# A change to a kernel

A Trainium2 kernel in raw Bass. Each change is traced through the code before it is run; then its result is given, and at the end why.

## The inputs

From the reference program:

~~~python
D_MODEL = 1024
BATCH = 1
SEQ = 128
DEPTH = 1
DEC_BATCH = 1
DEC_SEQ = 1024
PAST_LEN = 128
GRID_W = 64
ML_HEADS = 4
ML_DK = 128
ML_DV = 128
ML_WIDTH = ML_HEADS * ML_DV
HG_HEADS = 4
HG_DK = 128
HG_DV = 128
HG_WIDTH = HG_HEADS * HG_DV
AT_HEADS = 8
AT_KV_HEADS = 2
AT_GROUP = AT_HEADS // AT_KV_HEADS
AT_HD = 64
AT_WIDTH = AT_HEADS * AT_HD
N_BRANCH = 3
BRANCH_W = ML_WIDTH
FFN_HIDDEN = -(-8 * D_MODEL // (3 * 256)) * 256
CHUNK = 64
Q_BLOCK = 128
ROPE_THETA = 10000.0
EPS = 1e-6
IN_SIZES = (ML_HEADS * ML_DK, ML_HEADS * ML_DK, ML_WIDTH, ML_WIDTH, 2 * 2 * ML_HEADS,
            HG_HEADS * HG_DK, 2 * HG_HEADS * HG_DK, HG_WIDTH, HG_WIDTH,
            AT_HEADS * AT_HD, AT_KV_HEADS * AT_HD, AT_KV_HEADS * AT_HD, N_BRANCH * D_MODEL)
IN_COLS = 2 * ML_HEADS * ML_DK + 2 * ML_WIDTH + 4 * ML_HEADS + 3 * HG_HEADS * HG_DK + 2 * HG_WIDTH + (AT_HEADS + 2 * AT_KV_HEADS) * AT_HD + N_BRANCH * D_MODEL
~~~

The reference program's inputs, by name, type and shape:

~~~text
x_prompt: float32 [1, 128, 1024]
x_sample: float32 [1, 1024, 1024]
c: float32 [1, 1024]
cache_k: float32 [1, 1, 128, 2, 64]
cache_v: float32 [1, 1, 128, 2, 64]
state_ml_C: float32 [1, 1, 2, 4, 128, 128]
state_ml_n: float32 [1, 1, 2, 4, 128]
state_ml_m: float32 [1, 1, 2, 4]
state_hg_S: float32 [1, 1, 2, 4, 128, 128]
c_ctx: float32 [1024]
w_ada: float32 [1, 1024, 6144]
b_ada: float32 [1, 6144]
norm1_g: float32 [1, 1024]
norm2_g: float32 [1, 1024]
w_in: float32 [1, 1024, 8464]
ml_gate_b: float32 [1, 2, 2, 4]
ml_norm_g: float32 [1, 512]
hg_lb_logits: float32 [1, 2, 512]
hg_norm_g: float32 [1, 512]
q_norm_g: float32 [1, 64]
k_norm_g: float32 [1, 64]
w_branch: float32 [1, 3, 512, 1024]
w_out: float32 [1, 1024, 1024]
w_ffn_in: float32 [1, 1024, 5632]
w_ffn_out: float32 [1, 2816, 1024]
final_g: float32 [1024]
~~~

## The kernel

This version passes the check below. Parts that the changes do not touch are left out, as marked.

~~~python
from contextlib import ExitStack
import concourse.bass as bass
import numpy as np
from concourse import mybir
F32 = mybir.dt.float32
F32R = mybir.dt.float32r
I32 = mybir.dt.int32
BF16 = mybir.dt.bfloat16
ALU = mybir.AluOpType
ACT = mybir.ActivationFunctionType
AX = mybir.AxisListType
P = 128
D = 1024
KD = D // P
CTX, LAT = 128, 1024
T = CTX + LAT
NT = T // P
TH = T // 3
HEADS = 4
DK = 128
AH, KV, HD = 8, 2, 64
# ... lines 22 to 28 left out
UNIT = KD * HALF
NTB = 5
TLAST = 2 * P + 16
TW = NTB * 512 + TLAST
NFQ, NBG = 10, 12
GR = 32 + 4
# ... lines 35 to 37 left out
def three_passes(pe, out, lhs, rhs, first, last):
    for n, (a, b) in enumerate(HL):
        mm = pe.matmul(out, lhs[a], rhs[b], start=first and n == 0, stop=last and n == 2)
    return mm
# ... lines 42 to 52 left out
    def sb(self, name, shape, dt=F32):
        return self.stack.enter_context(self.nc.sbuf_tensor(f"{self.tag}_{name}", shape, dt))
    def sem(self, name):
        handle = self.nc.alloc_semaphore(f"{self.tag}_{name}")
        self.sems.append(handle)
        return handle
# ... lines 59 to 62 left out
        self.eng, self.sem, self.n = eng, sem, 0
# ... lines 64 to 79 left out
        mm = pe.matmul(g.ps[r, bank, :], g.sc[:, k, :], w[:, k, :], start=k < 4, stop=k >= KD - 4)
# ... lines 81 to 83 left out
        mm = pe.matmul(cols[:, 8 * b + 2 * t:8 * b + 2 * t + 2], row[:, t * P:t * P + P], g.sel[:], start=True, stop=True)
# ... lines 85 to 93 left out
def front(nc, g):
    io, ps = g.io, g.ps
    WL = 2 * P
    WK = WL + 16
    NR = 2
    GROUPS = ((0, 1), (1, 4), (5, 4))
    with Phase(nc, "prj") as ph:
# ... lines 101 to 107 left out
        raw = [ph.sb(f"raw{i}", [P, UNIT]) for i in range(NR)]
# ... lines 109 to 140 left out
        TB = NTB + 1
        NB = TB + NFQ
# ... lines 143 to 175 left out
            def put(n, x):
                for d in range(2):
                    sp.dma_start(g.gate_dram[:, 2 * n + d, :], x[32 * d:32 * d + HEADS, :]).then_inc(gout, 16)
# ... lines 179 to 450 left out
        def _(v):
# ... lines 452 to 483 left out
            def gates():
# ... lines 485 to 508 left out
                u, a, ws, wk, nm = gf, gi, keep, cum, m
                tiles = lambda x: x[:].rearrange("h (n p) -> h n p", p=P)
                wide = lambda x: x[:].unsqueeze(2).broadcast_to([GR, NT, P])
# ... lines 512 to 566 left out
class Gates:
    def __init__(self, g, ph, first, count, banks):
        self.g, self.first, self.count, self.banks = g, first, count, banks
        self.raw = [ph.sb(f"graw{i}", [P, KD, P]) for i in range(2)]
# ... lines 571 to 574 left out
        self.hi, self.lo, self.mm, self.ev = (ph.sem(n) for n in ("ghi", "glo", "gmm", "gev"))
# ... lines 576 to 607 left out
    def put(self, act, u):
        r = (self.first + u // 3) * P
        act.wait_ge(self.ev, u + 1)
        act.dma_start(self.g.bg_dram[r:r + P, u % 3 * TH:u % 3 * TH + TH], self.stage[u % 3][:]).then_inc(self.out[u % 3], 16)
    def store(self, act, n):
        for u in self._next("ACT", n, 3 * self.count):
            j, t = u // 3, u % 3
            act.wait_ge(self.mm, u + 1)
            if j:
                act.wait_ge(self.out[t], 16 * j)
            act.activation(self.stage[t][:], self.g.ps[:, self.banks[u % len(self.banks)], 0:TH], ACT.Copy).then_inc(self.ev, 1)
            if u:
                self.put(act, u - 1)
            if t == 2 and j + 2 < self.count:
                self.high(act, j + 2)
# ... lines 623 to 630 left out
def mlstm(nc, g):
    io, ps = g.io, g.ps
# ... lines 633 to 635 left out
    with Phase(nc, "mls") as ph:
# ... lines 637 to 656 left out
        sem = {n: ph.sem(n) for n in ("const", "r6", "wsl", "mol", "mask", "misc", "cols", "dx", "wsx", "qw", "smm", "pw",
                                      "kt", "kw", "cmm", "st", "omm", "dve", "y", "sq", "ss", "ms", "rstd", "yn", "ytm",
                                      "yte", "yout", "cout")}
# ... lines 660 to 663 left out
        def _(sp):
            gate = lambda h, lo, hi: g.gate_dram[h, lo:hi, :].rearrange("r t -> (r t)")
# ... lines 666 to 849 left out
                    act.wait_ge(sem["yout"], 16 * h)
# ... lines 851 to 853 left out
                act.dma_start(g.y_dram[h * P:h * P + P, :], yt[:]).then_inc(sem["yout"], 16)
# ... lines 855 to 861 left out
            act.wait_ge(sem["yout"], 16 * HEADS)
# ... lines 863 to 944 left out
def hgrn(nc, g):
    io, ps = g.io, g.ps
    LEVELS = 8
    OUT = (4, 5, 6)
    with Phase(nc, "hgr") as ph:
# ... lines 950 to 965 left out
        sem = {n: ph.sem(n) for n in ("const", "mask", "hfl", "gates", "ini", "lmm", "pc", "upd", "far", "diag", "ktm", "kte",
                                      "smm", "dve", "omm", "sq", "ss", "ms", "rstd", "yn", "ytm", "yte", "yout", "cout", "st")}
        gates = Gates(g, ph, 12, 12, (7,))
        block = ph.block()
        def taken(l, d):
# ... lines 971 to 978 left out
                    sp.wait_ge(sem["yout"], 16 * (h - 1))
# ... lines 980 to 1185 left out
                act.dma_start(g.y_dram[(HEADS + h) * P:(HEADS + h) * P + P, :], yt[:]).then_inc(sem["yout"], 16)
# ... lines 1187 to 1194 left out
            act.wait_ge(sem["yout"], 16 * HEADS)
        @block.vector
        def _(v):
# ... lines 1198 to 1206 left out
            def work(h):
# ... lines 1208 to 1212 left out
                def widen(l, d):
# ... lines 1214 to 1220 left out
                    wide = lambda b: t2[:, :, b:b + 1].broadcast_to([P, T // (2 * size), size])
# ... lines 1222 to 1289 left out
def attention(nc, g):
    io, ps = g.io, g.ps
# ... lines 1292 to 1294 left out
    G = AH // KV
    QS = HD ** -0.5
    with Phase(nc, "att") as ph:
# ... lines 1298 to 1316 left out
        qt = [ph.sb(f"qt{i}", [P, G * P], F32R) for i in range(KV)]
        qm = [ph.sb(f"qm{i}", [P, G * P], F32R) for i in range(KV)]
        prc, ptc = ph.sb("prc", [P, AH * P]), ph.sb("ptc", [P, AH * P])
        pt = [ph.sb(f"pt{i}", [P, G * P]) for i in range(3)]
        mx = ph.sb("mx", [P, 2])
        rs = ph.sb("rs", [P, KV, G])
# ... lines 1323 to 1330 stand in the diff
        SHIFTS = range(0, 3)
        use = lambda i, k: 2 + 5 * i + k
        @block.sync
        def _(sp):
            tok = lambda c, w: g.tok_dram[:, c:c + w].rearrange("(t p) v -> p t v", p=P)
            with nc.allow_non_contiguous_dma(reason="rows of 64 values"):
                sp.dma_start(kn[:].rearrange("p t h d -> p t (h d)"), tok(C_AK, KV * HD)).then_inc(sem["load"], 16)
# ... lines 1338 to 1353 stand in the diff
            sp.dma_start(g.outs["k"], kn[:, 0].rearrange("p h d -> p (h d)")).then_inc(sem["kout"], 16)
            sp.dma_start(g.outs["v"], g.tok_dram[0:CTX, C_AV:C_AV + KV * HD]).then_inc(sem["kout"], 16)
            with sp.Fori(0, 7) as i:
# ... lines 1357 to 1362 stand in the diff
            gp.memset(khalf[:], -0.5).then_inc(sem["const"], 1)
# ... lines 1364 to 1387 left out
        def turn_queries(pe, kv, bank):
            for a in range(G):
                mm = pe.transpose(ps[:, bank, a * P:a * P + P], qpart[kv][:, a, 1:H2].bitcast(F32), g.ident[:])
            return mm
        def turn_shifts(pe, kv, bank):
            for a in range(G):
                mm = pe.transpose(ps[0:H1, bank, a * P:a * P + P], qpart[kv][:, a, 0:H1].bitcast(F32), g.ident[:])
# ... lines 1395 to 1400 stand in the diff
                rows = (P, H1)[part]
                for kv in range(KV):
                    for t0, nt in ((0, 4), (4, 4), (8, 2)):
                        if n >= 6:
                            pe.wait_ge(sem["kte"], n - 5)
                        for t in range(nt):
                            mm = pe.transpose(ps[0:rows, n % 6, t * P:t * P + P],
# ... lines 1408 to 1429 stand in the diff
            for c in range(AH):
# ... lines 1431 to 1436 stand in the diff
            def shift_scores(n, kv, a):
                if not (isinstance(n, int) and n + a == 0):
                    pe.wait_ge(sem["mx"], 4 * n + a)
                for c in SHIFTS:
                    mm = pe.matmul(ps[:, c, 0:TH], qt[kv][:, a * P:a * P + P], kt[0][:, kv, c * TH:c * TH + TH],
                                   start=True, stop=True)
                mm.then_inc(sem["s1"], 1)
            def shifts(n, kv, u):
                pe.wait_ge(sem["nm"], 4 * n + 4)
                pe.wait_ge(sem["pte"], u)
                turn_shifts(pe, kv, PT).then_inc(sem["ptm"], 1)
            def scores(n, kv, j):
                pe.wait_ge(sem["ex"], 9 * n + j + 1)
                out, at = ps[:, ST + j % 3, :], slice(j * P, j * P + P)
                pe.matmul(out, kt[0][:, kv, at], qt[kv][:], start=True, stop=False)
                pe.matmul(out, kt[1][0:H1, kv, at], qm[kv][0:H1, :], start=False, stop=True).then_inc(sem["s2"], 1)
            def values(n, kv, j):
                pe.wait_ge(sem["ex"], 9 * n + j + 4)
                if j == 0:
                    pe.wait_ge(sem["on"], n + 1)
# ... lines 1457 to 1460 left out
                mm.then_inc(sem["pv"], 1)
            def output(u, i):
                pe.wait_ge(sem["on"], 2 * i + 1)
                pe.wait_ge(sem["pte"], u)
# ... lines 1465 to 1467 left out
                mm.then_inc(sem["ptm"], 1)
# ... lines 1469 to 1471 left out
                pe.wait_ge(sem["pte"], use(i, 0 if kv == 0 else 3))
                if more:
                    if kv == 0:
                        pe.wait_ge(sem["part"], 2 * i + 2)
                    else:
                        pe.wait_ge(sem["part"], 2 * i + 3)
# ... lines 1478 to 1483 left out
                            pe.wait_ge(sem["pte"], u + 1)
# ... lines 1485 to 1493 left out
            pe.sem_inc(sem["pv"], 3)
# ... lines 1495 to 1504 stand in the diff
            group(7, 0, True)
            group(7, 1, False)
# ... lines 1507 to 1533 stand in the diff
                act.wait_ge(sem["ptm"], u + 1)
                act.activation(qt[kv][:], ps[:, PT, :], ACT.Copy).then_inc(sem["pte"], 1)
            def shifts(u, kv):
                act.wait_ge(sem["ptm"], u + 1)
                act.activation(qm[kv][0:H1, :], ps[0:H1, PT, :], ACT.Copy).then_inc(sem["pte"], 1)
            def output(u, i):
                act.wait_ge(sem["ptm"], u + 1)
                act.wait_ge(sem["yout"], 16 * i + 16)
                act.activation(yt[:].rearrange("p t n -> p (t n)"), ps[:, PT, :], ACT.Copy).then_inc(sem["pte"], 1)
                act.wait_ge(sem["pte"], u + 1)
                act.dma_start(g.y_dram[2 * 4 * P:, bass.ds(i * P, P)].rearrange("(t p) n -> p t n", p=P), yt[:]).then_inc(sem["yout"], 16)
            def group(i, kv, more):
# ... lines 1546 to 1548 left out
                for j in range(NT):
                    act.wait_ge(sem["s2"], 9 * n + j + 1)
                    act.wait_ge(sem["pv"], 9 * n + j + 1)
# ... lines 1552 to 1561 stand in the diff
            group(7, 0, True)
# ... lines 1563 to 1568 stand in the diff
            wide = lambda x, n: x.unsqueeze(2).broadcast_to([P, n, HD])
# ... lines 1570 to 1576 left out
            gq = grow[:, 0, :].rearrange("p (d e) -> p d e", e=2)
# ... lines 1578 to 1583 stand in the diff
            v.sem_inc(sem["kpow"], 2)
# ... lines 1585 to 1607 left out
            def norm_b(n, table):
# ... lines 1609 to 1611 left out
                v.tensor_tensor(qn[:], q[:], wide(qrs[:], AH), ALU.mult).then_inc(sem["qd"], 1)
            def split(kv, done):
# ... lines 1614 to 1619 stand in the diff
            for kv in range(KV):
# ... lines 1621 to 1631 left out
            split(0, sem["part"])
            split(1, sem["part"])
# ... lines 1634 to 1643 left out
            v.sem_inc(sem["on"], 1)
            def shift(n, kv, a):
                v.wait_ge(sem["s1"], 4 * n + a + 1)
                v.tensor_reduce(mx[:, a % 2:a % 2 + 1], ps[:, 0:3, 0:TH], AX.XY, ALU.max).then_inc(sem["mx"], 1)
                v.wait_ge(sem["mx"], 4 * n + a + 1)
                v.tensor_scalar(qpart[kv][:, a, 0:1], mx[:, a % 2:a % 2 + 1], -1.0, None, ALU.mult).then_inc(sem["nm"], 1)
            def normed(n, kv):
                v.wait_ge(sem["pv"], 9 * n + 12)
                link(v.reciprocal(rs[:, kv], heads(OB)[:, :, HD]))
                v.tensor_tensor(yk[:, kv], heads(OB)[:, :, 0:HD], rs[:, kv].unsqueeze(2).broadcast_to([P, G, HD]),
                                ALU.mult).then_inc(sem["on"], 1)
            def ahead(kv):
                if kv == 0:
                    return
                v.wait_ge(sem["mlhi"], 6)
                for k in range(4):
                    v.tensor_tensor(g.ys0[:, 4 + k, :], g.ys0[:, 4 + k, :].bitcast(F32), g.ys0[:, k, :].bitcast(F32), ALU.subtract)
                for b in range(2):
                    v.tensor_tensor(g.wt[:, 2 + b, :], g.wraw[:, 2048 * b:2048 * b + 2048], g.wt[:, b, :].bitcast(F32), ALU.subtract)
# ... lines 1663 to 1667 left out
                            v.wait_ge(sem["ptm"], use(i, 0))
                        else:
                            v.wait_ge(sem["ptm"], use(i, 3))
                        split(kv, sem["part"])
# ... lines 1672 to 1689 left out
def blend(nc, g):
# ... lines 1691 to 1706 stand in the diff
        junk = free[:, 8 * D:9 * D]
        ss, ms, rstd = (ph.sb(n, [P, NT]) for n in ("ss", "ms", "rstd"))
# ... lines 1709 to 1714 stand in the diff
        x_out = [ph.sem(f"x_out{i}") for i in range(2)]
        y_hi, y_lo, w_hi, w_lo, wo_hi, wo_lo = (ph.sem(n) for n in ("y_hi", "y_lo", "w_hi", "w_lo", "wo_hi", "wo_lo"))
        mm_done, taken, bg_sig, summed, m_hi, m_lo = (ph.sem(n) for n in ("mm_done", "taken", "bg_sig", "summed", "m_hi", "m_lo"))
# ... lines 1718 to 1720 left out
        ahead, next_hi = ph.sem("ahead"), ph.sem("next_hi")
# ... lines 1722 to 1761 stand in the diff
                gp.wait_ge(pool, i + 2)
                gp.tensor_tensor(rstd[:, i:i + 1], ms[:, i:i + 1], half[:], ALU.pow).then_inc(rstd_done, 1)
# ... lines 1764 to 1788 stand in the diff
                        if t in (4, 7):
# ... lines 1790 to 1802 left out
            def square(i):
# ... lines 1804 to 1811 left out
                act.activation(xs[i % 2], x1[i % 2], ACT.Copy, scale=rstd[:, i:i + 1]).then_inc(xs_done, 1)
            def split(i):
                act.wait_ge(h_full, i + 1)
                act.activation(h[0][:, :, i * P:i * P + P], hm[i % 2][:], ACT.Copy).then_inc(h_hi, 1)
            for i in range(NT):
# ... lines 1817 to 1823 stand in the diff
            act.wait_ge(x_out[0], 16 * 5)
            act.wait_ge(x_out[1], 16 * 4)
        @block.vector
# ... lines 1827 to 1837 stand in the diff
                v.tensor_tensor(wo[k][1], quarter[k % 4], wo[k][0].bitcast(F32), ALU.subtract).then_inc(wo_lo, 1)
            def merged_lo(k):
                v.wait_ge(m_hi, k + 1)
# ... lines 1841 to 1856 stand in the diff
                        link(v.tensor_tensor(into, into, part[t % 2], ALU.add))
                    if n == 2:
                        v.tensor_tensor(into, into, part[t % 2], ALU.add).then_inc(summed, 1)
# ... lines 1860 to 1911 left out
            v.tensor_tensor(g.wt[:, 2, :], raw[0], g.wt[:, 0, :].bitcast(F32), ALU.subtract)
            modulated(NT - 1)
# ... lines 1914 to 1932 stand in the diff
                if i >= 2:
                    pe.wait_ge(scaled, i - 1)
                for k in range(KD):
                    mm = pe.transpose(ps[:, 4 + 2 * (i % 2) + k // 4, k % 4 * P:k % 4 * P + P], xs[i % 2][:, k * P:k * P + P],
                                      g.ident[:])
                mm.then_inc(turned, 1)
            pe.wait_ge(taken, 8 * NB)
# ... lines 1940 to 1953 left out
def ffn(nc, g):
    io, ps = g.io, g.ps
# ... lines 1956 to 1965 stand in the diff
        xp, junk = g.wtf[:, 0, D:2 * D], g.wtf[:, 2, D:2 * D]
# ... lines 1967 to 1969 left out
        w_in, o_in = ph.sem("w_in"), ph.sem("o_in")
        w_hi, w_lo, p_hi, p_lo, o_gated, o_hi, o_lo = (ph.sem(n) for n in ("w_hi", "w_lo", "p_hi", "p_lo", "o_gated", "o_hi", "o_lo"))
        gu_mm, silu, prod, a_hi, a_lo = (ph.sem(n) for n in ("gu_mm", "silu", "prod", "a_hi", "a_lo"))
        out_mm, added, cleared, x1_in, g2_in, last_in = (ph.sem(n) for n in ("out_mm", "added", "cleared", "x1_in", "g2_in", "last_in"))
        prompt, squared, rstd_done, y_done, y_out = (ph.sem(n) for n in ("prompt", "squared", "rstd_done", "y_done", "y_out"))
        GATE, UP, OUT = 0, 3, 6
        L, LS = NH - 1, 1
# ... lines 1977 to 1979 left out
        def _(sp):
            def load(j):
                sp.wait_ge(w_lo, j)
                sp.dma_start(raw, io["w_ffn_in"][bass.ds(j, 1)].rearrange("a p n -> (a p) n")).then_inc(w_in, 16)
            def load_out(j):
# ... lines 1985 to 1992 stand in the diff
            with sp.Fori(0, NH - 2) as i:
# ... lines 1994 to 1996 left out
            sp.dma_start(oraw, io["w_ffn_out"][L * P:L * P + P, :]).then_inc(o_in, 16)
            sp.wait_ge(w_lo, NH)
            sp.dma_start(g2p, g.gate_rows[0, D:2 * D].partition_broadcast(P)).then_inc(last_in, 16)
            sp.dma_start(fg, io["final_g"].partition_broadcast(P)).then_inc(last_in, 16)
            sp.wait_ge(gu_mm, 6 * L)
            sp.dma_start(xp, g.x1_dram[0:P, :]).then_inc(last_in, 16)
            for i in range(NT):
                sp.wait_ge(y_done, i + 1)
                dst = g.outs["y_sample"][i * P - P:i * P, :] if i else g.outs["y_prompt"]
# ... lines 2006 to 2080 left out
        def _(v):
            v.sem_inc(prod, 3)
            v.sem_inc(added, 2)
            def w_split(j, s, first=False):
                v.wait_ge(w_hi, j + 1)
                v.tensor_tensor(w[1][s].rearrange("p k n -> p (k n)"), raw1 if first else raw,
                                w[0][s].rearrange("p k n -> p (k n)").bitcast(F32), ALU.subtract).then_inc(w_lo, 1)
            def add(n, u, bank):
                dst = g.acc[:, u // 2, u % 2 * 512:u % 2 * 512 + 512]
                v.wait_ge(out_mm, n + u + 1)
                v.tensor_tensor(dst, dst, ps[:, bank, :], ALU.add).then_inc(added, 1)
# ... lines 2092 to 2094 left out
            def prompt_lo(j, s, hi, lo):
# ... lines 2096 to 2102 stand in the diff
            def times_up(j, t, n):
                r = slice(t * TH, t * TH + TH)
                v.wait_ge(gu_mm, 6 * j + n + 1)
                v.wait_ge(silu, 3 * j + t + 4)
                v.tensor_tensor(gate[:, r], gate[:, r], ps[:, UP + t, 0:TH], ALU.mult).then_inc(prod, 1)
            def a_split(j, s, t):
                r = slice(t * TH, t * TH + TH)
                v.wait_ge(a_hi, 3 * j + t + 1)
                v.tensor_tensor(a[1][s][:, r], gate[:, r], a[0][s][:, r].bitcast(F32), ALU.subtract).then_inc(a_lo, 1)
            def step(j, s, first=False):
# ... lines 2113 to 2121 left out
                for t in range(3):
# ... lines 2123 to 2126 left out
                    if not first:
# ... lines 2128 to 2134 stand in the diff
            with v.Fori(0, NH // 2 - 1) as i:
# ... lines 2136 to 2185 left out
        def _(pe):
            def out(j, s, us):
                for u in us:
# ... lines 2189 to 2196 left out
                    ws = [pw[0], pw[1]] if u < 2 else [x[s] for x in ow]
# ... lines 2198 to 2218 left out
            def last_out(u):
# ... lines 2220 to 2232 left out
                for j in (L - 1, L):
                    s = j % 2
                    ws = [x[s] for x in ow] if u >= 2 else pw if j < L else pw_last
# ... lines 2236 to 2252 left out
def build(nc, io, outs):
    with ExitStack() as stack:
        g = Core()
        g.io, g.outs = io, outs
        dram = lambda name, shape: nc.dram_tensor(name, shape, F32).ap()
        g.gate_rows = dram("gate_rows", [2, 2 * D])
        g.tok_dram = dram("tok_dram", [T, TW])
        g.feat_dram = dram("feat_dram", [NFQ * HALF, T])
        g.bg_dram = dram("bg_dram", [NBG * HALF, T])
        g.gate_dram = dram("gate_dram", [HEADS, 10, T])
# ... lines 2263 to 2268 stand in the diff
        g.mod = sb("mod", [P, 4, KD, 2])
# ... lines 2270 to 2282 left out
        with nc.sbuf_tensor("yf", [P, NT, D], F32) as g.yf:
            pass
        g.ys0 = sb("ys0", [P, KD, T], F32R)
        with nc.sbuf_tensor("wtf", [P, 4, UNIT], F32) as g.wtf:
            pass
        g.wt = sb("wt", [P, 4, UNIT], F32R)
        with nc.sbuf_tensor("wraw", [P, 2 * UNIT], F32) as g.wraw:
# ... lines 2290 to 2292 left out
        g.merged = sb("merged", [P, KD, T])
        with nc.sbuf_tensor("xf", [P, KD, T], F32) as g.xf:
            pass
        g.xb = sb("xb", [P, KD, T], F32R)
        with nc.sbuf_tensor("zf", [P, 6 * D + 5 * T], F32) as g.zf:
# ... lines 2298 to 2304 stand in the diff
    k, n = a.shape
    return np.ascontiguousarray(a.reshape(k // P, P, n // width, width).transpose(2, 1, 0, 3)
                                .reshape(n // width, P, k // P * width))
def lay_out(i):
    w_in = np.asarray(i["w_in"])[0]
# ... lines 2310 to 2318 left out
    wt = tok.reshape(2, 4, P, NTB, 512).transpose(3, 0, 2, 1, 4).reshape(2 * NTB, P, UNIT)
# ... lines 2320 to 2371 left out
def kernel(**inputs):
# ... lines 2373 to 2376 left out
    io = {name[3:]: nc.dram_tensor(name, a.shape, mybir.dt.from_np(a.dtype), kind="ExternalInput").ap()
          for name, a in arrays.items()}
    outs = {name: nc.dram_tensor(f"out_{name}", shape, F32, kind="ExternalOutput").ap() for name, shape in OUTS}
# ... lines 2380 to 2382 left out
    kv = (1, 1, CTX, KV, HD)
# ... lines 2384 to 2387 left out
~~~

## The check

Each version is built for the chip and then run in the instruction-level simulator with its race detector on. The run must end, and the outputs must be finite and agree with the reference within bounds. A version can fail by a data race, a semaphore race, a deadlock, NaN or inf, wrong values, a read of memory that it has not written, or a refusal by the build. The simulator fills memory that was never written with NaN and refuses most reads of bytes that still belong to an earlier tile.

## Change 1, to the kernel above

~~~diff
--- before.py
+++ after.py
@@ -1323,8 +1323,9 @@
         mxc, rsc = ph.sb("mxc", [P, AH]), ph.sb("rsc", [P, AH])
         y = ph.sb("y", [P, AH, HD])
         yt = ph.sb("yt", [P, 4, P])
+        b0st = [ph.sb(f"b0st{i}", [P, TH]) for i in range(3)]
         names = ("load qload const knd kpow kout ktm kte qd qpow rope cpart qtm qte csmm cmx cex cptm cpte comm cdone "
-                 "part s1 mx nm ptm pte s2 ex pv on yout kv dve mly mlw mlhi")
+                 "part s1 mx nm ptm pte s2 ex pv on yout kv dve mly mlw mlhi b0y b0w0 b0w1 b0yh b0wh b0yl b0wl b0mm b0ev b0out0 b0out1 b0out2")
         sem = {n: ph.sem(n) for n in names.split()}
         block = ph.block()
         PT, ST, OB = 3, 4, 7
@@ -1338,16 +1339,19 @@
                 sp.dma_start(kr[:, 8].rearrange("p h d -> p (h d)"), io["cache_k"]).then_inc(sem["load"], 16)
                 sp.dma_start(grow[:].rearrange("p a d -> p (a d)"), io["qk_g"].partition_broadcast(P)).then_inc(sem["load"], 16)
                 sp.dma_start(tab[:], io["rope"]).then_inc(sem["load"], 16)
+                for b in range(2):
+                    if b == 0:
+                        sp.dma_start(g.wraw[:, 0:2048], io["w_branch"][0]).then_inc(sem["b0w0"], 16)
+                    else:
+                        for k in range(4):
+                            sp.dma_start(g.ys0[:, 4 + k, :].bitcast(F32), g.y_dram[k * P:k * P + P, :]).then_inc(sem["b0y"], 16)
+                        sp.dma_start(g.wraw[:, 2048:4096], io["w_branch"][1]).then_inc(sem["b0w1"], 16)
                 sp.dma_start(q[:].rearrange("p h d -> p (h d)"), g.tok_dram[0:P, C_AQ:C_AQ + AH * HD]).then_inc(sem["qload"], 16)
                 for kv in range(KV):
                     src = g.tok_dram[:, C_AV + kv * HD:C_AV + kv * HD + HD]
                     sp.dma_start(va[:, 0:8, kv, 0:HD], src[CTX:T, :].rearrange("(t p) v -> p t v", p=P)).then_inc(sem["kv"], 16)
                     sp.dma_start(va[:, 9, kv, 0:HD], src[0:CTX, :]).then_inc(sem["kv"], 16)
                     sp.dma_start(va[:, 8, kv, 0:HD], io["cache_v"][:, kv * HD:kv * HD + HD]).then_inc(sem["kv"], 16)
-            for k in range(4):
-                sp.dma_start(g.ys0[:, 4 + k, :].bitcast(F32), g.y_dram[k * P:k * P + P, :]).then_inc(sem["mly"], 16)
-            for b in range(2):
-                sp.dma_start(g.wraw[:, 2048 * b:2048 * b + 2048], io["w_branch"][b]).then_inc(sem["mlw"], 16)
             sp.wait_ge(sem["qd"], 4)
             sp.dma_start(q[:].rearrange("p h d -> p (h d)"), g.tok_dram[P:2 * P, C_AQ:C_AQ + AH * HD]).then_inc(sem["qload"], 16)
             sp.wait_ge(sem["kpow"], 3)
@@ -1357,6 +1361,11 @@
                 sp.wait_ge(sem["qd"], 4 * i + 8)
                 sp.dma_start(q[:].rearrange("p h d -> p (h d)"),
                              g.tok_dram[bass.ds(i * P + 2 * P, P), C_AQ:C_AQ + AH * HD]).then_inc(sem["qload"], 16)
+            sp.wait_ge(sem["b0mm"], 24)
+            for k in range(4):
+                sp.dma_start(g.ys0[:, 4 + k, :].bitcast(F32), g.y_dram[(4 + k) * P:(5 + k) * P, :]).then_inc(sem["mly"], 16)
+            for b in range(2):
+                sp.dma_start(g.wraw[:, 2048 * b:2048 * b + 2048], io["w_branch"][2 + b]).then_inc(sem["mlw"], 16)
             sp.wait_ge(sem["kout"], 32)
         @block.gpsimd
         def _(gp):
@@ -1395,6 +1404,21 @@
             return mm
         @block.tensor
         def _(pe):
+            def branch(units):
+                for u in units:
+                    t, c = u // 3, u % 3
+                    if u == 0:
+                        pe.wait_ge(sem["b0yl"], 4)
+                    if u % 12 == 0:
+                        pe.wait_ge(sem["b0wl"], u // 12 + 1)
+                    if u >= 2:
+                        pe.wait_ge(sem["b0ev"], u - 1)
+                    ws = [g.wt[:, 2 * n + t // 4, :].rearrange("p (k n) -> p k n", k=4) for n in range(2)]
+                    for k in range(4):
+                        mm = three_passes(pe, ps[:, 6 + u % 2, 0:TH], [x[:, k, t % 4 * P:t % 4 * P + P] for x in ws],
+                                          [g.ys0[:, 4 * b + k, c * TH:c * TH + TH] for b in range(2)], k == 0, k == 3)
+                    mm.then_inc(sem["b0mm"], 1)
+            branch(range(0, 6))
             pe.wait_ge(sem["knd"], 6)
             n = 0
             for part in range(2):
@@ -1408,22 +1432,26 @@
                                               kpart[part][:, t0 + t, kv, :].bitcast(F32), g.ident[:])
                         mm.then_inc(sem["ktm"], 1)
                         n += 1
+            branch(range(6, 9))
             pe.wait_ge(sem["kte"], 12)
             pe.wait_ge(sem["cpart"], 2)
             for kv in range(KV):
                 turn_queries(pe, kv, kv)
                 mm = turn_shifts(pe, kv, 2 + kv)
             mm.then_inc(sem["qtm"], 1)
+            branch(range(9, 11))
             pe.wait_ge(sem["qte"], 4)
             for c in range(AH):
                 kv, at = c // G, slice(c % G * P, c % G * P + P)
                 pe.matmul(ps[:, 4 + kv, at], qt[kv][:, at], kt[0][:, kv, 9 * P:10 * P], start=True, stop=False)
                 mm = pe.matmul(ps[:, 4 + kv, at], qm[kv][0:H1, at], kt[1][0:H1, kv, 9 * P:10 * P], start=False, stop=True)
             mm.then_inc(sem["csmm"], 1)
+            branch(range(11, 14))
             pe.wait_ge(sem["cex"], 8)
             for c in range(AH):
-                mm = pe.transpose(ps[:, 6 + c // G, c % G * P:c % G * P + P], prc[:, c * P:c * P + P], g.ident[:])
+                mm = pe.transpose(ps[:, 2 + c // G, c % G * P:c % G * P + P], prc[:, c * P:c * P + P], g.ident[:])
             mm.then_inc(sem["cptm"], 1)
+            branch(range(14, 16))
             pe.wait_ge(sem["cpte"], 1)
             pe.wait_ge(sem["kv"], 96)
             pe.wait_ge(sem["const"], 3)
@@ -1431,6 +1459,7 @@
                 mm = pe.matmul(ps[:, c // G, c % G * H1:c % G * H1 + H1], ptc[:, c * P:c * P + P], va[:, 9, c // G, :],
                                start=True, stop=True)
             mm.then_inc(sem["comm"], 1)
+            branch(range(16, 18))
             def queries(u, kv):
                 pe.wait_ge(sem["pte"], u) if not (isinstance(u, int) and u == 0) else None
                 turn_queries(pe, kv, PT).then_inc(sem["ptm"], 1)
@@ -1495,10 +1524,14 @@
             pe.wait_ge(sem["cdone"], 1)
             pe.wait_ge(sem["part"], 1)
             queries(0, 0)
+            branch(range(18, 19))
             pe.wait_ge(sem["pte"], 1)
             for a in range(G):
                 shift_scores(0, 0, a)
+                branch(range(19 + a, 20 + a))
             shifts(0, 0, 1)
+            branch(range(23, 24))
+            pe.wait_ge(sem["b0ev"], 24)
             with pe.Fori(0, 7) as i:
                 group(i, 0, True)
                 group(i, 1, True)
@@ -1507,27 +1540,45 @@
             output(use(7, 3), 8)
         @block.scalar
         def _(act):
-            act.wait_ge(sem["mly"], 64)
+            def put(u):
+                t, c = u // 3, u % 3
+                act.wait_ge(sem["b0ev"], u + 1)
+                act.dma_start(g.b0_dram[t * P:t * P + P, c * TH:c * TH + TH], b0st[u % 3][:]).then_inc(sem[f"b0out{u % 3}"], 16)
+            def store(units):
+                for u in units:
+                    act.wait_ge(sem["b0mm"], u + 1)
+                    if u >= 3:
+                        act.wait_ge(sem[f"b0out{u % 3}"], 16 * (u // 3))
+                    act.activation(b0st[u % 3][:], ps[:, 6 + u % 2, 0:TH], ACT.Copy).then_inc(sem["b0ev"], 1)
+                    if u:
+                        put(u - 1)
+            act.wait_ge(sem["b0w0"], 16)
+            act.activation(g.wt[:, 0, :], g.wraw[:, 0:2048], ACT.Copy).then_inc(sem["b0wh"], 1)
+            act.wait_ge(sem["b0y"], 64)
             for k in range(4):
-                act.activation(g.ys0[:, k, :], g.ys0[:, 4 + k, :].bitcast(F32), ACT.Copy).then_inc(sem["mlhi"], 1)
-            act.wait_ge(sem["mlw"], 32)
-            for b in range(2):
-                act.activation(g.wt[:, b, :], g.wraw[:, 2048 * b:2048 * b + 2048], ACT.Copy).then_inc(sem["mlhi"], 1)
+                act.activation(g.ys0[:, k, :], g.ys0[:, 4 + k, :].bitcast(F32), ACT.Copy).then_inc(sem["b0yh"], 1)
+            act.wait_ge(sem["b0w1"], 16)
+            act.activation(g.wt[:, 1, :], g.wraw[:, 2048:4096], ACT.Copy).then_inc(sem["b0wh"], 1)
+            store(range(0, 6))
             for n in range(12):
                 act.wait_ge(sem["ktm"], n + 1)
                 part, kv, (t0, nt) = n // 6, n // 3 % 2, ((0, 4), (4, 4), (8, 2))[n % 3]
                 rows = (P, H1)[part]
                 act.activation(kt[part][0:rows, kv, t0 * P:(t0 + nt) * P], ps[0:rows, n % 6, 0:nt * P], ACT.Copy).then_inc(sem["kte"], 1)
+            store(range(6, 9))
             act.wait_ge(sem["qtm"], 1)
             for kv in range(KV):
                 act.activation(qt[kv][:], ps[:, kv, :], ACT.Copy).then_inc(sem["qte"], 1)
                 act.activation(qm[kv][0:H1, :], ps[0:H1, 2 + kv, :], ACT.Copy).then_inc(sem["qte"], 1)
+            store(range(9, 11))
             act.wait_ge(sem["cmx"], 1)
             for c in range(AH):
                 act.activation(prc[:, c * P:c * P + P], ps[:, 4 + c // G, c % G * P:c % G * P + P], ACT.Exp,
                                bias=mxc[:, c:c + 1], scale=QS).then_inc(sem["cex"], 1)
+            store(range(11, 14))
             act.wait_ge(sem["cptm"], 1)
-            act.activation(ptc[:].rearrange("p (a n) -> p a n", a=2), ps[:, 6:8, :], ACT.Copy).then_inc(sem["cpte"], 1)
+            act.activation(ptc[:].rearrange("p (a n) -> p a n", a=2), ps[:, 2:4, :], ACT.Copy).then_inc(sem["cpte"], 1)
+            store(range(14, 18))
             act.sem_inc(sem["ex"], 3)
             act.sem_inc(sem["yout"], 16)
             def queries(u, kv):
@@ -1552,10 +1603,27 @@
                     act.activation(pt[j % 3][:], ps[:, ST + j % 3, :], ACT.Exp, scale=QS).then_inc(sem["ex"], 1)
                     if j == 3 and kv == 0:
                         output(use(i, 1), i)
+                    if isinstance(i, int) and kv == 0 and j in (1, 4, 6, 7):
+                        ahead((1, 4, 6, 7).index(j))
+                    if isinstance(i, int) and kv == 1 and j in (1, 4):
+                        ahead(4 + j // 4)
                 if more:
                     shifts(use(i, 2 if kv == 0 else 4), 1 - kv)
+            def ahead(n):
+                if n == 0:
+                    act.wait_ge(sem["mly"], 64)
+                if n == 4:
+                    act.wait_ge(sem["mlw"], 32)
+                if n < 4:
+                    act.activation(g.ys0[:, n, :], g.ys0[:, 4 + n, :].bitcast(F32), ACT.Copy).then_inc(sem["mlhi"], 1)
+                else:
+                    b = n - 4
+                    act.activation(g.wt[:, b, :], g.wraw[:, 2048 * b:2048 * b + 2048], ACT.Copy).then_inc(sem["mlhi"], 1)
             queries(0, 0)
+            store(range(18, 23))
             shifts(1, 0)
+            store(range(23, 24))
+            put(23)
             with act.Fori(0, 7) as i:
                 group(i, 0, True)
                 group(i, 1, True)
@@ -1563,6 +1631,8 @@
             group(7, 1, False)
             output(use(7, 3), 8)
             act.wait_ge(sem["yout"], 16 * 10)
+            for i in range(3):
+                act.wait_ge(sem[f"b0out{i}"], 16 * 8)
         @block.vector
         def _(v):
             link = Chain(v, sem["dve"])
@@ -1578,6 +1648,15 @@
             for c, (e, t) in enumerate(((0, 0), (1, 1), (0, 1), (1, 0))):
                 link(v.tensor_tensor(qtab[:, :, c, :], tab[:, :, t, :],
                                      gq[:, :, e].unsqueeze(1).broadcast_to([P, NT - 1, HD // 2]), ALU.mult))
+            def weight_lo(b):
+                v.wait_ge(sem["b0wh"], b + 1)
+                v.tensor_tensor(g.wt[:, 2 + b, :], g.wraw[:, 2048 * b:2048 * b + 2048], g.wt[:, b, :].bitcast(F32),
+                                ALU.subtract).then_inc(sem["b0wl"], 1)
+            weight_lo(0)
+            for k in range(4):
+                v.wait_ge(sem["b0yh"], k + 1)
+                v.tensor_tensor(g.ys0[:, 4 + k, :], g.ys0[:, 4 + k, :].bitcast(F32), g.ys0[:, k, :].bitcast(F32),
+                                ALU.subtract).then_inc(sem["b0yl"], 1)
             v.wait_ge(sem["kpow"], 1)
             link(v.tensor_tensor(flat(kn[:]), flat(kn[:]), wide(krs[:], NT * KV), ALU.mult))
             link(v.tensor_tensor(flat(kn[:]), flat(kn[:]), grow[:, 1, :].unsqueeze(1).broadcast_to([P, NT * KV, HD]), ALU.mult))
@@ -1614,6 +1693,7 @@
                 x = qr[:].rearrange("p (a k) d -> p k a d", k=KV)[:, kv]
                 link(v.tensor_copy(qpart[kv][:, :, 1:H1], x))
                 v.tensor_tensor(qpart[kv][:, :, H1:H2], x, qpart[kv][:, :, 1:H1].bitcast(F32), ALU.subtract).then_inc(done, 1)
+            weight_lo(1)
             norm_a(0)
             norm_b(0, None)
             v.wait_ge(sem["qd"], 4)
@@ -1691,16 +1771,20 @@
     io, ps = g.io, g.ps
     KB, NB = 4, 3
     with Phase(nc, "mrg") as ph:
-        ys = [g.ys0[:], g.zb[:, 0:8 * T].rearrange("p (k t) -> p k t", t=T)]
+        wide = g.zb[:, 0:8 * T].rearrange("p (k t) -> p k t", t=T)
+        ys = [None, g.ys0[:], wide]
+        spare = g.ys0[:].rearrange("p k t -> p (k t)")
         raw = [g.wraw[:, 2048 * s:2048 * s + 2048] for s in range(2)]
         quarter = [g.wraw[:, D * i:D * i + D] for i in range(4)]
         w = [[g.wt[:, 2 * n + s, :] for s in range(2)] for n in range(2)]
-        wo = [[g.zb[:, 2 * D * k + D * n:2 * D * k + D * n + D] for n in range(2)] for k in range(4)]
+        wo = [[spare[:, 2 * D * k + D * n:2 * D * k + D * n + D] for n in range(2)] for k in range(4)]
         wo += [[g.wt[:, 2 * n + (k - 4) // 2, k % 2 * D:k % 2 * D + D] for n in range(2)] for k in range(4, KD)]
         bg = [g.xf[:, i, :] for i in range(4)]
         part = [g.xf[:, 4 + i, :] for i in range(2)]
-        g1 = g.zf[:, 8 * D:10 * D].rearrange("p (a n) -> p a n", a=2)
-        h = [g.ys0, g.xb]
+        done = [g.xf[:, 6 + i, :] for i in range(2)]
+        g1 = g.zf[:, 8 * T:8 * T + 2 * D].rearrange("p (a n) -> p a n", a=2)
+        h = [wide, g.xb]
+        g.h = h
         free = g.merged[:].rearrange("p k t -> p (k t)")
         xin, x1, xs, hm = ([free[:, (2 * n + i) * D:(2 * n + i + 1) * D] for i in range(2)] for n in range(4))
         hm = [x.rearrange("p (k n) -> p k n", k=KD) for x in hm]
@@ -1709,6 +1793,7 @@
         half = ph.sb("half", [P, 1])
         y_in = [ph.sem(f"y_in{k}") for k in range(KB)]
         w_in = [ph.sem(f"w_in{i}") for i in range(2)]
+        done_in = [ph.sem(f"done_in{i}") for i in range(2)]
         bg_in = [ph.sem(f"bg_in{i}") for i in range(4)]
         wo_in = [ph.sem(f"wo_in{i}") for i in range(4)]
         x_in = [ph.sem(f"x_in{i}") for i in range(2)]
@@ -1722,40 +1807,39 @@
         block = ph.block()
         @block.sync
         def _(sp):
-            for n in (1, 2):
-                if n == 2:
-                    sp.wait_ge(mm_done, 8)
-                for k in range(KB):
-                    r = (KB * n + k) * P
-                    sp.dma_start(ys[n % 2][:, KB + k, :].bitcast(F32), g.y_dram[r:r + P, :]).then_inc(y_in[k], 16)
-                for s in range(2):
-                    if n == 2:
-                        sp.wait_ge(w_lo, s + 1)
-                    sp.dma_start(raw[s], io["w_branch"][2 * n + s]).then_inc(w_in[s], 16)
-            for k in range(KD):
-                sp.wait_ge(w_lo if k < 4 else wo_lo, 3 + k // 2 if k < 4 else k - 3)
-                sp.dma_start(quarter[k % 4], io["w_out"][k * P:k * P + P, :]).then_inc(wo_in[k % 4], 16)
-            sp.wait_ge(mm_done, 16)
+            for i in range(2):
+                sp.dma_start(done[i], g.b0_dram[i * P:i * P + P, :]).then_inc(done_in[i], 16)
+            for k in range(KB):
+                r = (2 * KB + k) * P
+                sp.dma_start(ys[2][:, KB + k, :].bitcast(F32), g.y_dram[r:r + P, :]).then_inc(y_in[k], 16)
+            for s in range(2):
+                sp.dma_start(raw[s], io["w_branch"][4 + s]).then_inc(w_in[s], 16)
             for who in range(2):
                 sp.dma_start(g1[:, who, :], g.gate_rows[who, 0:D].partition_broadcast(P)).then_inc(g_in, 16)
+            for i in range(2, 8):
+                sp.wait_ge(taken, 2 * i - 3)
+                sp.dma_start(done[i % 2], g.b0_dram[i * P:i * P + P, :]).then_inc(done_in[i % 2], 16)
+            for k in range(KD):
+                sp.wait_ge(w_lo if k < 4 else wo_lo, 1 + k // 2 if k < 4 else k - 3)
+                sp.dma_start(quarter[k % 4], io["w_out"][k * P:k * P + P, :]).then_inc(wo_in[k % 4], 16)
             sp.wait_ge(m_lo, KD)
             sp.dma_start(xin[0], io["x_prompt"]).then_inc(x_in[0], 16)
             sp.dma_start(xin[1], io["x_sample"][0:P, :]).then_inc(x_in[1], 16)
             sp.wait_ge(wo_lo, KD)
             for s in range(2):
                 sp.dma_start(raw[s], io["w_ffn_in"][s]).then_inc(ahead, 16)
-            sp.dma_start(g.zf[:, 5 * D + 5 * T:6 * D + 5 * T], io["w_ffn_out"][0:P, :]).then_inc(ahead, 16)
             for i in range(2, NT):
                 sp.wait_ge(x1_done, i - 1)
                 sp.dma_start(xin[i % 2], io["x_sample"][i * P - P:i * P, :]).then_inc(x_in[i % 2], 16)
-            sp.wait_ge(ahead, 48)
+            sp.wait_ge(ahead, 32)
         @block.gpsimd
         def _(gp):
             gp.memset(half[:], -0.5).then_inc(pool, 1)
             for n in range(8 * NB):
                 if n >= 4:
                     gp.wait_ge(taken, n - 3)
-                gp.dma_start(bg[n % 4], g.bg_dram[n * P:n * P + P, :]).then_inc(bg_in[n % 4], 16)
+                r = (n if n >= 16 else n // 2 + 8 * (n % 2)) * P
+                gp.dma_start(bg[n % 4], g.bg_dram[r:r + P, :]).then_inc(bg_in[n % 4], 16)
             for i in range(NT):
                 gp.wait_ge(squared, i + 1)
                 gp.tensor_scalar(ms[:, i:i + 1], ss[:, i:i + 1], 1.0 / D, EPS, ALU.mult, ALU.add).then_inc(pool, 1)
@@ -1764,25 +1848,30 @@
         @block.scalar
         def _(act):
             def branch_hi(n, k):
-                act.wait_ge(y_in[k], 16 * n)
-                act.activation(ys[n % 2][:, k, :], ys[n % 2][:, KB + k, :].bitcast(F32), ACT.Copy).then_inc(y_hi, 1)
+                act.wait_ge(y_in[k], 16)
+                act.activation(ys[n][:, k, :], ys[n][:, KB + k, :].bitcast(F32), ACT.Copy).then_inc(y_hi, 1)
             def weight_hi(n, s):
-                act.wait_ge(w_in[s], 16 * n)
-                act.wait_ge(mm_done, 8 * n + 4 * s - 4)
+                act.wait_ge(w_in[s], 16)
+                act.wait_ge(mm_done, 4 + 4 * s)
                 act.activation(w[0][s], raw[s], ACT.Copy).then_inc(w_hi, 1)
             def out_hi(k):
                 act.wait_ge(wo_in[k % 4], 16 * (k // 4) + 16)
-                act.wait_ge(mm_done, 16 if k < 4 else 20 if k < 6 else 24)
+                act.wait_ge(mm_done, 8 if k < 4 else 12 if k < 6 else 16)
                 act.activation(wo[k][0], quarter[k % 4], ACT.Copy).then_inc(wo_hi, 1)
             def merged_hi(k):
                 act.wait_ge(summed, k + 1)
-                act.wait_ge(mm_done, 24)
+                act.wait_ge(mm_done, 16)
                 act.activation(h[0][:, k, :], g.merged[:, k, :], ACT.Copy).then_inc(m_hi, 1)
-            for n in range(NB):
+            def gate(m):
+                act.wait_ge(bg_in[m % 4], 16 * (m // 4) + 16)
+                act.activation(bg[m % 4], bg[m % 4], ACT.Sigmoid).then_inc(bg_sig, 1)
+            for n in (1, 2):
                 for t in range(8):
-                    m = 8 * n + t
-                    act.wait_ge(bg_in[m % 4], 16 * (m // 4) + 16)
-                    act.activation(bg[m % 4], bg[m % 4], ACT.Sigmoid).then_inc(bg_sig, 1)
+                    if n == 1:
+                        gate(2 * t)
+                        gate(2 * t + 1)
+                    else:
+                        gate(16 + t)
                     if n < 2:
                         if t < 4:
                             branch_hi(n + 1, t)
@@ -1817,7 +1906,7 @@
                 square(i)
                 if i:
                     split(i - 1)
-            act.wait_ge(ahead, 48)
+            act.wait_ge(ahead, 32)
             act.wait_ge(o_mm, NT)
             act.activation(g.wt[:, 0, :], raw[0], ACT.Copy).then_inc(next_hi, 1)
             split(NT - 1)
@@ -1827,11 +1916,11 @@
         def _(v):
             link = Chain(v, dve)
             def branch_lo(n, k):
-                x = ys[n % 2]
-                v.wait_ge(y_hi, KB * (n - 1) + k + 1)
+                x = ys[n]
+                v.wait_ge(y_hi, k + 1)
                 v.tensor_tensor(x[:, KB + k, :], x[:, KB + k, :].bitcast(F32), x[:, k, :].bitcast(F32), ALU.subtract).then_inc(y_lo, 1)
             def weight_lo(n, s):
-                v.wait_ge(w_hi, 2 * (n - 1) + s + 1)
+                v.wait_ge(w_hi, s + 1)
                 v.tensor_tensor(w[1][s], raw[s], w[0][s].bitcast(F32), ALU.subtract).then_inc(w_lo, 1)
             def out_lo(k):
                 v.wait_ge(wo_hi, k + 1)
@@ -1841,16 +1930,19 @@
                 if k == 4:
                     v.wait_ge(summed, KD)
                 v.tensor_tensor(h[1][:, k, :], g.merged[:, k, :], h[0][:, k, :].bitcast(F32), ALU.subtract).then_inc(m_lo, 1)
-            for n in range(NB):
+            for n in (1, 2):
                 for t in range(8):
-                    m = 8 * n + t
-                    if n and t == 0:
-                        weight_lo(n, 1)
-                    v.wait_ge(mm_done, m + 1)
+                    if n == 2 and t == 0:
+                        weight_lo(2, 1)
+                    m = 2 * t + 1 if n == 1 else 16 + t
+                    into = g.merged[:, t, :]
+                    if n == 1:
+                        v.wait_ge(done_in[t % 2], 16 * (t // 2) + 16)
+                        v.wait_ge(bg_sig, m)
+                        v.tensor_tensor(into, done[t % 2], bg[(m - 1) % 4], ALU.mult).then_inc(taken, 1)
+                    v.wait_ge(mm_done, 8 * (n - 1) + t + 1)
                     v.wait_ge(bg_sig, m + 1)
-                    into = g.merged[:, t, :]
-                    dst = part[t % 2] if n else into
-                    v.tensor_tensor(dst.rearrange("p (a n) -> p a n", a=3), ps[:, 3 * (t % 2):3 * (t % 2) + 3, 0:TH],
+                    v.tensor_tensor(part[t % 2].rearrange("p (a n) -> p a n", a=3), ps[:, 3 * (t % 2):3 * (t % 2) + 3, 0:TH],
                                     bg[m % 4].rearrange("p (a n) -> p a n", a=3), ALU.mult).then_inc(taken, 1)
                     v.wait_ge(taken, m + 1)
                     if n == 1:
@@ -1914,19 +2006,19 @@
             split(NT - 1)
         @block.tensor
         def _(pe):
-            for m in range(8 * NB):
-                n, t, s = m // 8, m % 8, m % 8 // 4
-                if n and t == 0:
-                    pe.wait_ge(y_lo, KB * n)
-                if n and t % 4 == 0:
-                    pe.wait_ge(w_lo, 2 * (n - 1) + s + 1)
+            for m in range(16):
+                n, t, s = 1 + m // 8, m % 8, m % 8 // 4
+                if n == 2 and t == 0:
+                    pe.wait_ge(y_lo, KB)
+                if n == 2 and t % 4 == 0:
+                    pe.wait_ge(w_lo, s + 1)
                 if m >= 2:
-                    pe.wait_ge(taken, m - 1)
+                    pe.wait_ge(taken, 2 * m - 2 if m < 10 else m + 7)
                 ws = [x[s].rearrange("p (k n) -> p k n", k=KB) for x in w]
                 for c in range(3):
                     for k in range(KB):
                         mm = three_passes(pe, ps[:, 3 * (t % 2) + c, 0:TH], [x[:, k, t % 4 * P:t % 4 * P + P] for x in ws],
-                                          [ys[n % 2][:, KB * b + k, c * TH:(c + 1) * TH] for b in range(2)], k == 0, k == KB - 1)
+                                          [ys[n][:, KB * b + k, c * TH:(c + 1) * TH] for b in range(2)], k == 0, k == KB - 1)
                 mm.then_inc(mm_done, 1)
             def turn(i):
                 pe.wait_ge(xs_done, i + 1)
@@ -1956,10 +2048,11 @@
     with Phase(nc, "ffn") as ph:
         raw, raw1 = g.wraw[:, 0:UNIT], g.wraw[:, UNIT:2 * UNIT]
         w = [[g.wt[:, 2 * n + i, :].rearrange("p (k n) -> p k n", k=KD) for i in range(2)] for n in range(2)]
-        ow = [[g.zb[:, (2 * n + i) * D:(2 * n + i + 1) * D] for i in range(2)] for n in range(2)]
-        oraw, g2 = g.zf[:, 5 * D + 5 * T:6 * D + 5 * T], g.zf[:, 4 * D:5 * D]
-        gate = g.zf[:, 5 * D:5 * D + T]
-        a = [[g.zb[:, 5 * D + (2 * n + i + 1) * T:5 * D + (2 * n + i + 2) * T] for i in range(2)] for n in range(2)]
+        spare, spare_f = g.ys0[:].rearrange("p k t -> p (k t)"), g.yf[:].rearrange("p t d -> p (t d)")
+        a = [[spare[:, (2 * n + i) * T:(2 * n + i + 1) * T] for i in range(2)] for n in range(2)]
+        ow = [[spare[:, 4 * T + (2 * n + i) * D:4 * T + (2 * n + i + 1) * D] for i in range(2)] for n in range(2)]
+        gate, oraw = g.zf[:, 8 * T:9 * T], g.zf[:, 9 * T:9 * T + D]
+        g2 = [spare_f[:, 4 * T + 4 * D:8 * T], g.zf[:, 9 * T + D:9 * T + D + 512]]
         pw = [g.wrawr[:, UNIT + n * D:UNIT + n * D + D] for n in range(2)]
         pw_last = [g.wt[:, 2 * n, 0:D] for n in range(2)]
         fg, g2p = g.wraw[:, 0:D], g.wraw[:, D:2 * D]
@@ -1985,8 +2078,9 @@
                 sp.wait_ge(o_lo, j)
                 sp.dma_start(oraw, io["w_ffn_out"][bass.ds(j * P, P), :]).then_inc(o_in, 16)
             sp.sem_inc(w_in, 32)
-            sp.sem_inc(o_in, 16)
-            sp.dma_start(g2, g.gate_rows[1, D:2 * D].partition_broadcast(P)).then_inc(g2_in, 16)
+            sp.dma_start(oraw, io["w_ffn_out"][0:P, :]).then_inc(o_in, 16)
+            for n in range(2):
+                sp.dma_start(g2[n], g.gate_rows[1, D + 512 * n:D + 512 * n + 512].partition_broadcast(P)).then_inc(g2_in, 16)
             for i in range(0, LAT // P, 4):
                 sp.dma_start(g.acc[:, 1 + i:5 + i, :],
                              g.x1_dram[P + i * P:P + (i + 4) * P, :].rearrange("(t p) d -> p t d", p=P)).then_inc(x1_in, 16)
@@ -2096,7 +2190,8 @@
                 v.wait_ge(p_hi, j + 1)
                 v.tensor_tensor(lo, oraw, hi.bitcast(F32), ALU.subtract).then_inc(p_lo, 1)
                 v.wait_ge(p_lo, j + 1)
-                v.tensor_tensor(oraw, oraw, g2, ALU.mult).then_inc(o_gated, 1)
+                v.tensor_tensor(oraw[:, 0:512], oraw[:, 0:512], g2[0], ALU.mult)
+                v.tensor_tensor(oraw[:, 512:D], oraw[:, 512:D], g2[1], ALU.mult).then_inc(o_gated, 1)
             def out_lo(j, s):
                 v.wait_ge(o_hi, j + 1)
                 v.tensor_tensor(ow[1][s], oraw, ow[0][s].bitcast(F32), ALU.subtract).then_inc(o_lo, 1)
@@ -2128,7 +2223,7 @@
                         adds(j - 1, range(u + 2, u + 3))
                     a_split(j, s, t)
             v.sem_inc(w_lo, 1)
-            v.wait_ge(g2_in, 16)
+            v.wait_ge(g2_in, 32)
             step(0, 0, first=True)
             v.wait_ge(cleared, 1)
             v.wait_ge(x1_in, 32)
@@ -2263,6 +2358,7 @@
         g.decay_dram = dram("decay_dram", [HEADS, 2, NT])
         g.y_dram = dram("y_dram", [3 * 4 * P, T])
         g.x1_dram = dram("x1_dram", [T, D])
+        g.b0_dram = dram("b0_dram", [KD * P, T])
         sb = lambda n, s, d=F32: stack.enter_context(nc.sbuf_tensor(n, s, d))
         g.ps = stack.enter_context(nc.psum_tensor("ps", [P, 8, 512], F32))
         g.ident = sb("ident", [P, P])
@@ -2298,7 +2394,6 @@
             pass
         g.zb = sb("zb", [P, 6 * D + 5 * T], F32R)
         blend(nc, g)
-        g.h = [g.ys0, g.xb]
         g.acc = g.merged[:].rearrange("p k t -> p (k t)").rearrange("p (t d) -> p t d", d=D)
         ffn(nc, g)
 def units(a, width):
~~~

### Trace

1. Hunks in order.
- Attention: `b0st`, three [P, TH] tiles (4608 bytes per partition), and twelve `b0*` semaphores.
- SP: `w_branch[0]`, `w_branch[1]` and four y tiles load into `wraw` and `ys0[4..7]`. After the query loop and `b0mm` 24 come branch 1's y tiles and `w_branch[2..3]`.
- PE: 24 `branch` units in banks 6 and 7. The prompt transposes move to banks 2 and 3.
- ACT: split, `store`, `put`, and `ahead` inside group 7. DVE: `weight_lo`, y lo.
- blend: only n = 1, 2 are computed and branch 0 comes from `b0_dram`. `wide` (zb) becomes ys[2] and h[0], `wo[0..3]` move to ys0, `done` takes xf 6 and 7, and g1 moves to 8T.
- ffn: `a`, `ow` and half of `g2` move into ys0 (view `g.yf`); `gate`, `oraw` and the rest of `g2` go behind 8T in zf. The `oraw` load moves here.
- build: `b0_dram` is added and `g.h` is set in blend.

2. Are attention's PSUM banks safe? Unit u writes bank 6 + u%2 after `pe.wait_ge(sem["b0ev"], u - 1)`, which is unit u-2's evacuation. u=2 waits 1, u=13 waits 12, u=23 waits 22. Key transposes use n%6 = 0..5, prompt scores 4 and 5, prompt output 0 and 1. The moved transposes enter banks 2 and 3 after `qte` 4, which covers ACT's read of both. Bank 2 or 3 is next written after `cpte` 1. Loop scores use banks 4..6 and OB is 7; `pe.wait_ge(sem["b0ev"], 24)` closes both.

3. Do PE and ACT interleave without a cycle? PE units 0..5 need `b0yl` 4 and `b0wl` 1. DVE gives them before its `kpow` wait, from ACT's hi copies, which need only SP loads. ACT stores 0..5 before the first `ktm` wait, and PE issues those units before it. Unit 11 needs `b0ev` 10, given by `store(range(9, 11))`. Unit 12 needs `b0wl` 2, and `weight_lo(1)` stands before `norm_a(0)`, ahead of the prompt work. Unit 13 needs `b0ev` 12, and ACT reaches it after `cex`, for which PE has already issued `csmm`. Unit 16 needs 15, from `store(range(14, 18))`. Unit 22 needs 21, and ACT stores 18..22 before `shifts(1, 0)`. PE unit 23 needs 22, then ACT stores 23. No cycle appears.

4. Staging: unit 3 reuses slot 0 after `b0out0` 16, and put(0) was issued at store(1). Unit 21 waits 112, which is seven puts. The final wait of 16*8 matches eight puts per slot. `put` waits `b0ev` u+1 before the DMA reads the stage.

5. Does branch 1's load overwrite live operands? SP waits `b0mm` 24. The last PE read of ys0 and wt is behind it, and so is `b0wl` 2, hence DVE's read of wraw. ACT `ahead(0)` waits `mly` 64 and `ahead(4)` waits `mlw` 32; six `mlhi` increments meet DVE's wait of 6. In group (7,1) ACT reaches j=4 without a shift from DVE, since `more` is false. The call site of DVE's `ahead` is hidden.

6. Blend counters. `taken`: n=1 gives 2t+1 and 2t+2, n=2 gives 17+t, total 24, which meets `8 * NB`. PE m=2 waits 2, m=9 waits 16, m=10 waits 17, m=15 waits 22; each is the evacuation of m-2. bg row for n=2t is t and for 2t+1 is 8+t; the refill wait n-3 is the consumption of n-4. The `done` refill waits 2i-3: i=2 waits 1, i=7 waits 11, and `done_in` for t=7 is 64. These agree.

7. Blend storage. `wo[0..3]` occupy ys0 0..8191, written after `mm_done` 8, when n=1 has left ys0. `merged_hi` writes wide after `mm_done` 16. `wo[4..5]` wait 12 and `wo[6..7]` wait 16. quarter 0 and 1 wait `w_lo` 1, 2 and 3 wait 2. g1 is 9216..11263, clear of wide. xb 6 and 7 are overwritten by DVE after its own reads of `done`. This part closes.

8. `ahead` is now 2 DMAs, 32, and both printed waits say 32. `oraw` is loaded in ffn with `o_in` 16, replacing the `sem_inc`. The next printed load of `oraw` waits on `o_lo`.

9. ffn sizes. `a` is ys0 0..4607, `ow` 4608..8703, `g2[0]` 8704..9215, so 9216 is full. zf: gate 9216..10367, oraw 10368..11391, g2[1] 11392..11903, exactly the end. h[0] is zb 0..9215, disjoint. The two g2 loads give 32, and DVE waits 32.

10. Does anything else in ffn still use ys0? build declares `nc.sbuf_tensor("yf", [P, NT, D], F32) as g.yf` over ys0, a token-major tile of nine rows of D. front, mlstm and hgrn print no use, and the old blend keeps ys0 as feature-major operands. ffn ends with `sp.wait_ge(y_done, i + 1)` and a store of one [P, D] row per i; its source line is left out. In the old code ys0 was h[0], dead after the last gate/up matmul, while `a` and `ow` lay in zb. A final y tile in `g.yf[:, i]` would have been free then.

11. What if that tile is the y destination? y row 0 would cover ys0 0..1023, inside `a[0][0]` (0..1151). `last_out(u)` takes both `for j in (L - 1, L)`, so both a slots are read for every u. If y row 0 follows only the adds of its own tile, PE still reads `a[0][0]` for later u. Rows 5..7 would fall on `ow`. The diff adds no wait between the end of `out_mm` and the final norm. The y write itself is in left-out lines, so this stays an inference from the alias's shape and from finding no other printed use.

12. Weighing. Attention's new pipeline and blend's counters close on printed waits. The riskiest new access is the placing of `a` and `ow` under `g.yf`, where no printed line orders a final-output write after the last out matmuls. The forecast is a data race on SBUF between the final y rows and PE's reads of `a`/`ow`, with a pass left open if y is written elsewhere.

Verdict before the run: it fails with a data race (chance of passing: 42 in 100).

### Result

The version passed the check.

## Why change 1 passed

A near version failed with a semaphore race:

~~~text
SemaphoreRace: Activation (I-12344) waits for semaphore $138 att_b0w >= 16, which can be met by SP (I-11280) (incremented it to 16) and also by SP (I-11285) (incremented it to 32): on hardware the wait may pass after either.
~~~

From that version to this one (the hunks that bear on the fault; one other is left out):

~~~diff
--- before.py
+++ after.py
@@ -1326,5 +1326,5 @@
         b0st = [ph.sb(f"b0st{i}", [P, TH]) for i in range(3)]
         names = ("load qload const knd kpow kout ktm kte qd qpow rope cpart qtm qte csmm cmx cex cptm cpte comm cdone "
-                 "part s1 mx nm ptm pte s2 ex pv on yout kv dve mly mlw mlhi b0y b0w b0yh b0wh b0yl b0wl b0mm b0ev b0out")
+                 "part s1 mx nm ptm pte s2 ex pv on yout kv dve mly mlw mlhi b0y b0w0 b0w1 b0yh b0wh b0yl b0wl b0mm b0ev b0out0 b0out1 b0out2")
         sem = {n: ph.sem(n) for n in names.split()}
         block = ph.block()
@@ -1342,9 +1342,9 @@
                 for b in range(2):
                     if b == 0:
-                        sp.dma_start(g.wraw[:, 0:2048], io["w_branch"][0]).then_inc(sem["b0w"], 16)
+                        sp.dma_start(g.wraw[:, 0:2048], io["w_branch"][0]).then_inc(sem["b0w0"], 16)
                     else:
                         for k in range(4):
                             sp.dma_start(g.ys0[:, 4 + k, :].bitcast(F32), g.y_dram[k * P:k * P + P, :]).then_inc(sem["b0y"], 16)
-                        sp.dma_start(g.wraw[:, 2048:4096], io["w_branch"][1]).then_inc(sem["b0w"], 16)
+                        sp.dma_start(g.wraw[:, 2048:4096], io["w_branch"][1]).then_inc(sem["b0w1"], 16)
                 sp.dma_start(q[:].rearrange("p h d -> p (h d)"), g.tok_dram[0:P, C_AQ:C_AQ + AH * HD]).then_inc(sem["qload"], 16)
                 for kv in range(KV):
@@ -1544,19 +1544,19 @@
                 t, c = u // 3, u % 3
                 act.wait_ge(sem["b0ev"], u + 1)
-                act.dma_start(g.b0_dram[t * P:t * P + P, c * TH:c * TH + TH], b0st[u % 3][:]).then_inc(sem["b0out"], 16)
+                act.dma_start(g.b0_dram[t * P:t * P + P, c * TH:c * TH + TH], b0st[u % 3][:]).then_inc(sem[f"b0out{u % 3}"], 16)
             def store(units):
                 for u in units:
                     act.wait_ge(sem["b0mm"], u + 1)
                     if u >= 3:
-                        act.wait_ge(sem["b0out"], 16 * (u - 2))
+                        act.wait_ge(sem[f"b0out{u % 3}"], 16 * (u // 3))
                     act.activation(b0st[u % 3][:], ps[:, 6 + u % 2, 0:TH], ACT.Copy).then_inc(sem["b0ev"], 1)
                     if u:
                         put(u - 1)
-            act.wait_ge(sem["b0w"], 16)
+            act.wait_ge(sem["b0w0"], 16)
             act.activation(g.wt[:, 0, :], g.wraw[:, 0:2048], ACT.Copy).then_inc(sem["b0wh"], 1)
             act.wait_ge(sem["b0y"], 64)
             for k in range(4):
                 act.activation(g.ys0[:, k, :], g.ys0[:, 4 + k, :].bitcast(F32), ACT.Copy).then_inc(sem["b0yh"], 1)
-            act.wait_ge(sem["b0w"], 32)
+            act.wait_ge(sem["b0w1"], 16)
             act.activation(g.wt[:, 1, :], g.wraw[:, 2048:4096], ACT.Copy).then_inc(sem["b0wh"], 1)
             store(range(0, 6))
~~~

The easiest place to break is ACT's first read of `g.wraw[:, 0:2048]`, since SP queues both weight loads with no wait between them.

In the near version both loads incremented `b0w` by 16, and ACT waited for 16, then for 32. The message says the wait for 16 "can be met by" either of two SP increments. The DMA page supports it: engines finish independently, and two DMAs in flight that share a semaphore can fill each other's count. So 16 did not prove that the first half had landed.

Here each load has its own semaphore, `b0w0` and `b0w1`, and each wait for 16 is that load's full count. `b0y` may be shared by four loads because its only wait is for 64, the total.

The staging stores follow the same rule. Slot u % 3 uses `b0out{u % 3}`, and the wait `16 * (u // 3)` equals everything issued on that slot: 16 at unit 3, 112 at unit 21. Put u+3 comes only after that wait, so one put per semaphore is in flight. The near version's single `b0out` with `16 * (u - 2)` shares the weakness; the message does not name it.

The rule comes from the message and the DMA page. The pass is a simulator result.

On a chip. No chip run of this version is shown, and a pass in the simulator leaves that open.

The trace in hindsight. Steps 10 and 11 went wrong. They turned the declaration `nc.sbuf_tensor("yf", [P, NT, D], F32) as g.yf` into a final-output tile written while PE still read `a` and `ow`. The only printed use of that name is the change's own `spare_f = ... g.yf[:]`, an F32 view for `g2[0]`. The printed store loop waits on `y_done` and gives no source, so an alias's shape could support no race. Step 12 still made it the forecast.

Step 4 counted the slots correctly but did not ask which increments can meet each wait. Step 3 said that the hi copies "need only SP loads" and never checked the two waits `act.wait_ge(sem["b0w0"], 16)` and `act.wait_ge(sem["b0w1"], 16)` against loads in flight together. Those printed lines show one load per semaphore. The forecast race between final y rows and PE's reads of `a` and `ow` has no printed support, and this run, which passed, reported no such race.

To carry over. When a change adds several DMAs that may be in flight together, check that every increment a wait does not count is ordered after the wait or after the increments that the wait counted; where one is ordered after neither, order it so, wait for the total, or give the wait a semaphore of its own. A tile's alias is not evidence of a write.
